# A change to a kernel

A Trainium2 kernel in raw Bass. Each change is traced through the code before it is run; then its result is given, and at the end why.

## The inputs

From the reference program:

~~~python
D_MODEL = 1024
BATCH = 1
SEQ = 512
DEPTH = 1
HEAD_DIM = 64
D_MIX = D_MODEL
D_MOBA = D_MIX // 2
D_RET = D_MIX - D_MOBA
N_HEADS_MOBA = D_MOBA // HEAD_DIM
N_HEADS_RET = D_RET // HEAD_DIM
N_PROJ = 3 * D_MOBA + 4 * D_RET
MOBA_BLOCK = 256
MOBA_TOPK = 3
Q_BLOCK = 128
RET_CHUNK = 256
REL_BUCKETS = 32
REL_MAX_DIST = 128
ROPE_BASE = 10000.0
D_FF = ((8 * D_MODEL // 3 + 255) // 256) * 256
CONV_WIDTH = 3
EPS = 1e-6
NEG = -1e30
kernel_name = 'hybrid_moba_retention_block'
_drawn_inputs = setup_inputs
def setup_inputs(seed: int = 0) -> dict:
    key = jax.random.key(seed)
    ks = jax.random.split(key, 12)
    L = DEPTH
    def nrm(k, shape, scale):
        return jax.random.normal(k, shape, jnp.float32) * scale
    return {
        'x': nrm(ks[0], (BATCH, SEQ, D_MODEL), 1.0),
        'norm_mix_pre': 1.0 + nrm(ks[1], (L, D_MODEL), 0.05),
        'w_in': nrm(ks[2], (L, D_MODEL, N_PROJ), D_MODEL ** -0.5),
        'rel_bias': nrm(ks[3], (REL_BUCKETS, N_HEADS_MOBA), 0.5),
        'w_out': nrm(ks[4], (L, D_MIX, D_MODEL), D_MIX ** -0.5),
        'norm_mix_post': 1.0 + nrm(ks[5], (L, D_MODEL), 0.05),
        'norm_ffn_pre': 1.0 + nrm(ks[6], (L, D_MODEL), 0.05),
        'w_up': nrm(ks[7], (L, D_MODEL, 2 * D_FF), D_MODEL ** -0.5),
        'conv_w': nrm(ks[8], (L, CONV_WIDTH, 2 * D_FF), CONV_WIDTH ** -0.5),
        'conv_b': nrm(ks[9], (L, 2 * D_FF), 0.02),
        'w_down': nrm(ks[10], (L, D_FF, D_MODEL), D_FF ** -0.5),
        'norm_ffn_post': 1.0 + nrm(ks[11], (L, D_MODEL), 0.05),
    }
def setup_inputs(seed=0):
    import zlib
    import numpy as np
    out = dict(_drawn_inputs(seed))
    spreads = {}
    factors = {'conv_b': 3.396}
    for name, (base, spread) in spreads.items():
        noise = np.random.default_rng([zlib.crc32(name.encode()), seed]).standard_normal(out[name].shape)
        drawn = base * np.exp(spread * noise) if base else spread * noise
        out[name] = __import__('jax').numpy.asarray(drawn.astype(out[name].dtype))
    for name, factor in factors.items():
        out[name] = (out[name] * factor).astype(out[name].dtype)
    return out
~~~

## The kernel

This version passes the check below. Parts that the changes do not touch are left out, as marked.

~~~python
import math
from contextlib import ExitStack
import concourse.bass as bass
import numpy as np
from concourse import mybir
F32 = mybir.dt.float32
F32R = mybir.dt.float32r
ALU = mybir.AluOpType
ACT = mybir.ActivationFunctionType
AX = mybir.AxisListType
P = 128
SEQ, D = 512, 1024
HD = 64
HEADS = 8
DMIX = HEADS * HD
PAIRS = HEADS // 2
DFF = 2816
FT = DFF // P
KT = D // P
ST = SEQ // P
EPS = 1e-6
BUCKETS, MAX_DIST = 32, 128
VEC = SEQ + P
GROUPS = [1, 0, 2, 4, 3, 5, 6]
KA, QA, VA, KR, QR, VR, GR = range(7)
NU = 7
OUT0 = NU * PAIRS
UP0 = OUT0 + 2 * KT
SWEEP = FT // 2
SLOTS = 4
PLAIN = 2
UP_WHEN = {1: 0, 2: 4, 7: 5, 4: 9, 6: 10, 5: 13, 3: 15}
_steady = sorted((7 * (i - PLAIN) + w, (p, i)) for i in range(PLAIN, SWEEP) for p, w in UP_WHEN.items())
_steady += [(at, ("plain", PLAIN - 1, j)) for j, at in enumerate((1, 2, 6, 8))]
_tail = [(5, SWEEP - 2), (4, SWEEP - 1), (3, SWEEP - 2), (6, SWEEP - 1), ("down", 0), ("down", 1),
         (5, SWEEP - 1), ("down", 2), ("down", 3), (3, SWEEP - 1)]
UP_UNITS = [("plain", 0, j) for j in range(4)] + [u for _, u in sorted(_steady, key=lambda e: e[0]) if u not in _tail] + _tail
UP_AT = {u: n for n, u in enumerate(UP_UNITS)}
EARLY_DOWN = 4
PLAIN_DONE = UP_AT["plain", PLAIN - 1, 3] + 1
UP_LOADS = {1: (0, 0), 4: (1, 1), 2: (0, 1)}
UP_ADDS = {7: (1, 0), 6: (1, 1), 3: (0, 1), 5: (1, 0)}
UP_NEXT = {1: 7, 7: 6, 6: 3, 4: 5}
DOWN0 = UP0 + len(UP_UNITS) - EARLY_DOWN
COUPLES = 6
DOWN_UNITS = [(1, 0), (1, 1), (1, 2), (5, 0), (1, 3), (5, 1), (6, 0), (1, 4), (5, 2), (1, 5), (5, 3),
              (6, 1), (5, 4), (6, 2), (5, 5), (6, 3), (4, 0), (6, 4), (4, 1), (6, 5), (4, 2), (4, 3),
              (3, 0), (4, 4), (4, 5), (3, 1), (3, 2), (3, 3), (3, 4), (7, 0), (3, 5), (7, 1), (7, 2),
              (7, 3), (7, 4), (7, 5), (2, 0), (2, 1), (2, 2), (2, 3), (2, 4), (2, 5)]
TAIL_UNITS = 3
DOWN_AT = {u: n for n, u in enumerate(DOWN_UNITS)}
CHAINS = {"x": ((1, (0, 0)), (5, (0, 1)), (6, (1, 1)), (4, (1, 0))),
          "y": ((3, (1, 1)), (7, (0, 1))),
          "z": ((2, (1, 0)),)}
STAGE = {p: (c, k) for c, stages in CHAINS.items() for k, (p, _) in enumerate(stages)}
BLOCK = {p: b for stages in CHAINS.values() for p, b in stages}
CHAIN_ORDER = [(STAGE[p][0], g) for p, g in DOWN_UNITS if STAGE[p][1] == 0]
RAWS = 6
F_EARLY = {(2, 5): (0,), (2, 7): (1,), (2, 8): (2,), (2, 9): (3,), (2, 10): (4,), (5, 9): (5,), ("down", 0): (6,),
           (5, 10): (7,), (3, 10): (8,)}
F_DIFF = {(2, 4): 0, (2, 6): 1, (5, 7): 2, (5, 8): 3}
F_SLOTS = 17
def shares_at(n):
    def upto(k):
        return min(9 if k < 10 else k + min(max(k - 11, 0) // 3, 6), len(DOWN_UNITS))
    return range(upto(n - 1), upto(n))
def pairs_of(g):
    return 2 if g < COUPLES - 1 else 1
def raw_of(n):
    p, g = DOWN_UNITS[n]
    return (4, 5, 3, 0, 2, 1)[CHAIN_ORDER.index((STAGE[p][0], g)) % RAWS]
def slot_of(n):
    if n < OUT0:
        return n % NU % SLOTS
    return (n - OUT0) % SLOTS
def down_n(k):
    return UP0 + UP_AT["down", k] if k < EARLY_DOWN else DOWN0 + k
def unit_of(n):
    if n < UP0:
        return ("in", n)
    return UP_UNITS[n - UP0] if n < UP0 + len(UP_UNITS) else ("down", n - DOWN0)
def raw_slot_of(n):
    kind, i = unit_of(n)[:2]
    if kind == "in":
        return slot_of(n)
    if kind == "down":
        return raw_of(i)
    if kind == "plain":
        return unit_of(n)[2]
    if kind == 2:
        return 5
    return (2, 3)[i % 2] if kind in (4, 5) else (4, 0, 1)[(i - PLAIN) % 3]
def is_added(n):
    kind, i = unit_of(n)[:2]
    return STAGE[DOWN_UNITS[i][0]][1] > 0 if kind == "down" else kind in UP_ADDS
def is_loaded(n):
    return not is_added(n)
def loads_of_slot(n):
    return sum(raw_slot_of(m) == raw_slot_of(n) and is_loaded(m) for m in range(n + 1))
def adds_of_slot(n):
    return sum(raw_slot_of(m) == raw_slot_of(n) and is_added(m) for m in range(n + 1))
def before_in_slot(n):
    return max((m for m in range(n) if raw_slot_of(m) == raw_slot_of(n)), default=None)
def freed_at(n):
    return max((m + 1 for m in range(n) if slot_of(m) == slot_of(n)), default=0)
POOL_TO = 1
def lo_count(n):
    if n < POOL_TO:
        return n + 1
    return n + 1 - POOL_TO
def at_turn(f, n, i, per_turn):
    if isinstance(i, int):
        return f(n + i * per_turn)
    a, b = f(n + per_turn), f(n + 2 * per_turn)
    return (b - a) * i + (2 * a - b)
def window(dram, head, rows):
    return bass.AP(dram, head * VEC, [[1, P], [VEC, rows], [1, SEQ]])
def build(nc, x, norm_mix_pre, w_in, rel_bias, w_out, norm_mix_post, norm_ffn_pre, w_up,
          conv_w, conv_b, w_down, norm_ffn_post, rotary, decay, onehot, out):
    ctx = ExitStack()
    with ctx:
        def sb(name, shape, dt=F32):
            return ctx.enter_context(nc.sbuf_tensor(name, shape, dt))
        def sem(name):
            return ctx.enter_context(nc.semaphore(name))
        xs = sb("xs", [P, ST, D])
        hT = sb("hT", [P, 2, KT, SEQ], F32R)
        yT = sb("yT", [P, 2, KT, SEQ], F32R)
        klA, klR = yT[:, :, PAIRS - 1, :], yT[:, :, KT - 1, :]
        ws = sb("ws", [P, SLOTS, 2, D], F32R)
        raw = sb("raw", [P, SLOTS, D])
        gains = sb("gains", [P, 2, D])
        ident = sb("ident", [P, P])
# ... lines 134 to 149 left out
        with ExitStack() as below:
            below.enter_context(nc.sbuf_tensor("rows_below", [P, (FT - 4) * SEQ], F32))
            fy = below.enter_context(nc.sbuf_tensor("fy", [P, 2, SEQ], F32R))
        work = sb("work", [P, 11776])
        with ExitStack() as mixer:
            qsA, ksA, qsR, ksR = [mixer.enter_context(nc.sbuf_tensor(name, [P, 2, SEQ], F32R))
                                  for name in ("qsA", "ksA", "qsR", "ksR")]
# ... lines 157 to 202 left out
        def raw_unit(n):
            c = raw_of(n)
            return (late[:, c - 4, :] if c >= 4 else raw[:, c, :])[:, 0:512 * pairs_of(DOWN_UNITS[n][1])]
# ... lines 206 to 223 left out
        def f_operand(n):
            p, g = DOWN_UNITS[n]
# ... lines 226 to 232 left out
        S_BANK, T_BANK, YA_BANK, YR_BANK = (2, 3), (4, 5), 6, 7
# ... lines 234 to 327 left out
        def _(sp):
            def load_x(s):
                sp.dma_start(xs[:, s, :], x[0, s * P:(s + 1) * P, :]).then_inc(x_loaded[s], 16)
            def load(n, i, per_turn, source, k_major=True):
# ... lines 332 to 338 left out
                dst = raw[:, c, :]
                if k_major:
                    dst = dst.rearrange("p (k n) -> p k n", n=source.shape[-1])
                sp.dma_start(dst, source).then_inc(raw_loaded[c], 16)
# ... lines 343 to 376 left out
            for n in range(UP0 + 4, UP0 + len(UP_UNITS)):
# ... lines 378 to 384 left out
            for n, (p, g) in enumerate(DOWN_UNITS):
# ... lines 386 to 399 left out
        def _(pool):
# ... lines 401 to 453 left out
            for i in range(PAIRS):
# ... lines 455 to 457 left out
                double_keys(ksA, aq_hi, aq_double, i)
# ... lines 459 to 476 left out
            for n, unit in enumerate(UP_UNITS):
# ... lines 478 to 485 left out
            for n, (p, g) in enumerate(DOWN_UNITS):
# ... lines 487 to 499 left out
        def _(pe):
            def three(dst, st_hi, st_lo, mv_hi, mv_lo, p, start, stop, onto=False):
                st, mv = ((st_hi, mv_hi), (st_hi, mv_lo), (st_lo, mv_hi))[p]
                return nc.tensor.matmul(dst, st, mv, start=start, stop=stop, skip_group_check=onto)
# ... lines 504 to 514 left out
            def column_unit(n, dst, m0, m1, part=slice(0, SEQ), finish=True):
                c = slot_of(n)
                for m in range(m0, m1):
                    k, p = divmod(m, 3)
                    cols = slice(k * P, (k + 1) * P)
                    ins = three(dst[:, part], ws[:, c, 0, cols], ws[:, c, 1, cols], hT[:, 0, k, part], hT[:, 1, k, part],
# ... lines 521 to 534 left out
                        pe.wait_ge(evacuated, 2 * i)
                    if j in (2, 3):
                        pe.wait_ge(aq_lo, 2 * i + (j - 1))
                    if j == 4:
                        pe.wait_ge(evacuated, 2 * i + 1)
                    if j == 5:
                        pe.wait_ge(cos_done, 2 * i + 1)
                    if j == 6 and not first:
                        pe.wait_ge(r_gated, i)
                column_unit(j, bank[UNIT_BANK[j]], m0, m1)
            def ret_values(k):
                pe.wait_ge(evacuated, 2 * k + 2)
                pe.wait_ge(a_probsT, 8 * k + 8)
                for t in range(ST):
                    ins = nc.tensor.transpose(bank[T_BANK[0]][:, t * P:(t + 1) * P], vR[:, t * P:(t + 1) * P], ident[:])
                ins.then_inc(vR_turned, 1)
            def ret_scores(k, u):
                h, mt = ret_block(u)
                if u == 0:
                    pe.wait_ge(rq_lo, 2 * k + 2)
                    pe.wait_ge(rq_double, 2 * k + 2)
                    pe.wait_ge(a_biased, 8 * k + 8)
                if u >= 2:
                    pe.wait_ge(r_decayed, 8 * k + u - 1)
                dst, tile, wide = bank[S_BANK[u % 2]][:, 0:width(mt)], slice(mt * P, (mt + 1) * P), slice(SEQ - width(mt), SEQ)
                nc.tensor.matmul(dst, ksR[:, h, tile], qsR[:, h, wide], start=True, stop=False)
                nc.tensor.matmul(dst, klR[:, h, tile], qsR[:, h, wide], start=False, stop=True).then_inc(r_scores, 1)
            def ret_mix(k):
                pe.wait_ge(vR_ready, k + 1)
                pe.wait_ge(gate_ready, k + 1)
                pe.wait_ge(r_decayed, 8 * k + 8)
                for mt in range(ST - 1, -1, -1):
                    for h in range(2):
                        ins = nc.tensor.matmul(bank[YR_BANK][HD * h:HD * h + HD, SEQ - width(mt):SEQ],
                                               vRrow[:, mt, HD * h:HD * h + HD], retp[:, h, packed(mt):packed(mt) + width(mt)],
                                               start=mt == 3, stop=mt == 0)
                ins.then_inc(r_pv, 1)
            def ret_rows(k):
                pe.wait_ge(r_copied, k + 1)
                for t in range(ST):
                    ins = nc.tensor.transpose(bank[YR_BANK][:, t * P:(t + 1) * P],
                                              centered[:, t * P:(t + 1) * P], ident[:])
                ins.then_inc(r_rows, 1)
            def ret_turn_out(k):
                pe.wait_ge(r_normed, k + 1)
                for t in range(ST):
                    ins = nc.tensor.transpose(bank[YR_BANK][:, t * P:(t + 1) * P],
                                              centered[:, t * P:(t + 1) * P], ident[:])
                ins.then_inc(r_turned, 1)
            def moba_values(i, first):
                pe.wait_ge(evacuated, 2 * i + 1)
                if first:
                    pe.wait_ge(bvec_ready, 2)
                    pe.wait_ge(conv_ready, 3)
                for t in range(ST):
                    ins = nc.tensor.transpose(bank[T_BANK[1]][:, t * P:(t + 1) * P], vA[:, t * P:(t + 1) * P], ident[:])
                ins.then_inc(vA_turned, 1)
            def moba_scores(i, u, first):
                h, qt = moba_block(u)
                if u == 0:
                    pe.wait_ge(aq_double, 2 * i + 2)
                    pe.wait_ge(aq_lo, 2 * i + 2)
                if u < 2 and not first:
                    pe.wait_ge(r_decayed, 8 * i)
                if u >= 2:
                    pe.wait_ge(a_biased, 8 * i + u - 1)
                dst, tile, wide = bank[S_BANK[u % 2]][:, 0:width(qt)], slice(qt * P, (qt + 1) * P), slice(SEQ - width(qt), SEQ)
                nc.tensor.matmul(dst, qsA[:, h, tile], ksA[:, h, wide], start=True, stop=False)
                nc.tensor.matmul(dst, qsA[:, h, tile], klA[:, h, wide], start=False, stop=True).then_inc(a_scores, 1)
            def moba_turn(i, u):
                qt = moba_block(u)[1]
                pe.wait_ge(a_probs, 8 * i + u + 1)
                if u < 2:
                    pe.wait_ge(vA_ready, i + 1)
                else:
                    pe.wait_ge(a_probsT, 8 * i + u - 1)
                for t in range(qt + 1):
                    ins = nc.tensor.transpose(bank[T_BANK[u % 2]][:, t * P:(t + 1) * P],
                                              probs[:, u % 4, t * P:(t + 1) * P], ident[:])
                ins.then_inc(a_turned, 1)
            def moba_mix(i, first):
                if not first:
                    pe.wait_ge(a_ylo, i)
                pe.wait_ge(a_probsT, 8 * i + 8)
                for kt in range(ST - 1, -1, -1):
                    for h in range(2):
                        ins = nc.tensor.matmul(bank[YA_BANK][HD * h:HD * h + HD, SEQ - width(kt):SEQ],
                                               vArow[:, kt, HD * h:HD * h + HD], probsT[h][:, kt, SEQ - width(kt):SEQ],
                                               start=kt == 3, stop=kt == 0)
                ins.then_inc(a_pv, 1)
            def mixer_turn(i, first):
                for r in range(6 if first else 0, 9):
                    project(i, r // 3, 8 * (r % 3), 8 * (r % 3) + 8)
                    if not first:
                        if r == 0:
                            ret_values(i - 1)
                        if r < 8:
                            ret_scores(i - 1, r)
                for u in range(12):
                    project(i, 3 + u // 3, 8 * (u % 3), 8 * (u % 3) + 8)
                    if u == 0:
                        if not first:
                            ret_mix(i - 1)
                        moba_values(i, first)
                    if u == 1 and not first:
                        ret_rows(i - 1)
                    if u == 7 and not first:
                        ret_turn_out(i - 1)
                    if u == 11:
                        moba_mix(i, first)
                    if u in (0, 2, 4, 6):
                        moba_scores(i, u, first)
                        moba_scores(i, u + 1, first)
                    if u in (3, 5, 7, 9):
                        moba_turn(i, u - 3)
                        moba_turn(i, u - 2)
            pe.wait_ge(ident_set, 2)
            warm(22)
            turn_rows(0)
            warm(2)
            turn_rows(1)
            warm(8)
            def term(n, p, part, first, last):
                c = slot_of(n)
                for k in range(KT):
                    cols = slice(k * P, (k + 1) * P)
                    ins = three(bank[n][:, part], ws[:, c, 0, cols], ws[:, c, 1, cols], hT[:, 0, k, part], hT[:, 1, k, part],
                                p, first and k == 0, last and k == KT - 1)
                return ins
            pe.wait_ge(h_hi, 4)
            pe.wait_ge(w_hi, 1)
            term(0, 0, FRONT, True, False)
            pe.wait_ge(h_lo, 4)
            term(0, 1, FRONT, False, False)
            pe.wait_ge(w_lo_pool, 1)
# ... lines 670 to 763 left out
            def up_product(n):
                p, i = UP_UNITS[n]
# ... lines 766 to 786 left out
                for r in range(2):
                    first = p == 1 or (p == 7 and r == 0)
                    if p in (7, 4):
                        dst = bank[y_bank(i)][:, 256 * r:256 * r + 256]
                    else:
                        dst = bank[x_pair(i)[r]][:, 0:256] if p == 2 else bank[x_pair(i)[r]][:, 256:512]
                    for k in range(4):
                        cols = slice(k * 256 + r * P, k * 256 + r * P + P)
                        for m in range(3):
                            ins = three(dst, ws[:, c, 0, cols], ws[:, c, 1, cols],
# ... lines 797 to 799 left out
            def down_rows(n, r):
                p, g = DOWN_UNITS[n]
# ... lines 802 to 810 left out
            def down_unit(n):
                p, g = DOWN_UNITS[n]
# ... lines 813 to 819 left out
            for n in range(4, len(UP_UNITS)):
                kind, i = UP_UNITS[n][:2]
                if kind == "plain":
                    j = UP_UNITS[n][2]
# ... lines 824 to 827 left out
                elif kind == "down":
                    if i == 0:
                        pe.wait_ge(gtap0, FT - 4)
                    if DOWN_UNITS[i] == (5, 0):
# ... lines 832 to 835 left out
            for n, (p, g) in enumerate(DOWN_UNITS[:-TAIL_UNITS]):
                if n < EARLY_DOWN:
                    continue
                if g == 0 and p == 6:
                    pe.wait_ge(p4_kept, SWEEP - PLAIN)
# ... lines 841 to 849 left out
            tail = range(len(DOWN_UNITS) - TAIL_UNITS, len(DOWN_UNITS))
# ... lines 851 to 859 left out
        def _(act):
# ... lines 861 to 915 left out
            def evacuate(i, j, dst):
                act.wait_ge(unit_done, at_turn(lambda n: n + 1, j, i, NU))
                nc.scalar.activation(dst, bank[UNIT_BANK[j]][:], ACT.Copy).then_inc(evacuated, 1)
# ... lines 919 to 932 left out
            def moba_stack(i, side, first):
# ... lines 934 to 936 left out
                stack_hi(bank[UNIT_BANK[KA + side]], ksA, qsA, side, aq_hi)
# ... lines 938 to 1077 left out
            def gate_gelu(i, r):
                act.wait_ge(gtap0, 2 * i + r + 1)
                nc.scalar.activation(ca[:, r, :], ca[:, r, :], ACT.Gelu_apprx_tanh).then_inc(gelu_done, 1)
# ... lines 1081 to 1088 left out
            def up_post(n):
                act.wait_ge(unit_done, UP0 + n + 1)
                if UP_UNITS[n][0] == "plain":
                    _, i, j = UP_UNITS[n]
                    if j % 2 == 0:
                        gate_tap2(i, j // 2, bank[UP_BANK[i][j]][:])
                    else:
                        value_tap2(i, j // 2, bank[UP_BANK[i][j]][:])
                        gate_gelu(i, j // 2)
                    return
                p, i = UP_UNITS[n]
# ... lines 1100 to 1120 left out
                if p == 6 and done and i < SWEEP - 1:
                    gate_gelu(i - 1, 0)
                if p == 2 and done >= 2:
                    gate_gelu(i - 2, 1)
                if p == 5:
                    value_tap2s(i)
                if (p, i) == ("down", 0):
                    gate_gelu(SWEEP - 2, 0)
                if (p, i) == ("down", 1):
                    gate_gelu(SWEEP - 2, 1)
            def f_hi_of(n):
                p, g = DOWN_UNITS[n]
# ... lines 1133 to 1135 left out
                elif m >= 3:
                    act.wait_ge(unit_done, UP0 + UP_AT[(1, 2, 7, 4, 6, 5, 3)[(m - 3) // 2], SWEEP - 1] + 1)
                elif 0 <= m < 2:
                    act.wait_ge(unit_done, UP0 + PLAIN_DONE)
                elif m < 0:
                    act.wait_ge(t_lo, 4)
                if p in (1, 4, 2):
                    act.wait_ge(f_ready, min(4 * g + 4, FT))
                if p == 5:
                    act.wait_ge(f_diff, g + 1)
                if p == 6:
                    act.wait_ge(f_sum2, g + 1)
                if p == 3:
                    act.wait_ge(f_sum4, g + 1)
                if p == 7:
                    act.wait_ge(f_sum3, g + 1)
                nc.scalar.activation(two(f_unit(n, 0), g), f_operand(n), ACT.Copy).then_inc(f_hi, 1)
            def down_hi(n):
                c, w = slot_of(down_n(n)), 512 * pairs_of(DOWN_UNITS[n][1])
                if is_added(down_n(n)):
                    act.wait_ge(raw_added[raw_of(n)], 16 * adds_of_slot(down_n(n)))
                else:
                    act.wait_ge(raw_loaded[raw_of(n)], 16 * loads_of_slot(down_n(n)))
                act.wait_ge(unit_done, freed_at(down_n(n)))
                nc.scalar.activation(ws[:, c, 0, 0:w], raw_unit(n), ACT.Copy).then_inc(w_hi, 1)
            def first_copy():
                act.wait_ge(f_ready, FT)
                for r in range(2):
                    act.wait_ge(first_half, 1) if r == 0 else act.wait_ge(unit_done, DOWN0 + DOWN_AT[1, COUPLES - 1] + 1)
                    nc.scalar.activation(first_sum[:, r, :], bank[DOWN_BANK[1][r]][:], ACT.Copy).then_inc(first_copied, 1)
            def fifth_copy():
                act.wait_ge(c11_done, SWEEP - PLAIN)
                act.wait_ge(unit_done, DOWN0 + DOWN_AT[5, COUPLES - 1] + 1)
                for r in range(2):
                    nc.scalar.activation(g_sum[:, r, :], bank[DOWN_BANK[5][r]][:], ACT.Copy).then_inc(fifth_copied, 1)
            SQUARES = ((0, 1), (1, 1), (2, 0), (2, 1), (3, 0), (3, 1), (0, 0), (1, 0))
            def block_square(k):
                s, half = SQUARES[k]
                if k < 6:
                    act.wait_ge(block_done, k + 1)
                    src = block_sum(s, half)
                else:
                    act.wait_ge(first_half, 7) if s == 0 else act.wait_ge(unit_done, DOWN0 + len(DOWN_UNITS))
                    src = bank[DOWN_BANK[2][s]][:]
                if k:
                    act.wait_ge(block_sq, k)
                nc.scalar.activation(djunk, src, ACT.Square, scale=D ** -0.5,
                                     accum_out=osum[:, ST + s, half:half + 1]).then_inc(block_sq, 1)
            def blocks_hi(m):
                act.wait_ge(t_sum, 8)
                if m == 0:
                    act.wait_ge(unit_done, UP0)
                p = (7, 4, 6, 5)[m]
                nc.scalar.activation(t_block(p, 0), tF[m], ACT.Copy).then_inc(t_hi, 1)
            AHEAD = 4
            for n in range(len(UP_UNITS)):
                if unit_of(UP0 + n + AHEAD)[0] == "down":
                    down_hi(unit_of(UP0 + n + AHEAD)[1])
                else:
                    up_split_hi(n + AHEAD)
                up_post(n)
                if n < 4:
                    blocks_hi(n)
                for m in F_EARLY.get(UP_UNITS[n], ()):
                    f_hi_of(m)
            last = {p: DOWN_AT[p, COUPLES - 1] for p in range(1, 8)}
            for n in range(AHEAD + EARLY_DOWN, len(DOWN_UNITS)):
                down_hi(n)
                if 1 <= n - AHEAD - EARLY_DOWN < 3:
                    gate_gelu(SWEEP - 1, n - AHEAD - EARLY_DOWN - 1)
                for m in shares_at(n):
                    f_hi_of(m)
                if n == last[1] + 4:
                    first_copy()
                if n == last[5] + 4:
                    fifth_copy()
                if n == last[3] + 5:
                    block_square(0)
                    block_square(1)
                if n == last[7] + 4:
                    block_square(2)
                    block_square(3)
                if n == last[7] + 5:
                    block_square(4)
                    block_square(5)
            block_square(6)
            block_square(7)
        @block.vector
        def _(dve):
            def f32(ap):
                return ap.bitcast(F32)
            def split_lo(n, i=0, per_turn=0):
                c = slot_of(n)
                dve.wait_ge(w_hi, at_turn(lambda m: m + 1, n, i, per_turn))
                nc.vector.tensor_tensor(ws[:, c, 1, :], raw[:, c, :], f32(ws[:, c, 0, :]), ALU.subtract).then_inc(w_lo, 1)
            def normed_rows(t):
                dve.wait_ge(rstd_done, t + 1)
                if t >= 2:
                    dve.wait_ge(h_turned, 2 * (t - 1))
                nc.vector.scalar_tensor_tensor(hrow[:, t % 2, :], xs[:, t % ST, :], rstd[:, t:t + 1],
                                               gains[:, 0, :], ALU.mult, ALU.mult).then_inc(h_rows, 1)
            def h_low(t):
                banks = H_BANK[t]
                s = t % ST
                for half in range(2):
                    dve.wait_ge(h_hi, 2 * t + half + 1)
                    if ST <= t < ST + 2:
                        dve.wait_ge(h_kept, 2 * (t - ST) + half + 1)
                    cols = (slice(None), slice(4 * half, 4 * half + 4), slice(s * P, (s + 1) * P))
                    nc.vector.tensor_tensor(hT[:, 1, 4 * half:4 * half + 4, s * P:(s + 1) * P],
                                            bank[banks[half]][:].rearrange("p (k c) -> p k c", k=4),
                                            f32(hT[:, 0, 4 * half:4 * half + 4, s * P:(s + 1) * P]),
                                            ALU.subtract).then_inc(h_lo, 1)
            dve.wait_ge(gains_loaded, 16)
            normed_rows(0)
            normed_rows(1)
            h_low(0)
            h_low(1)
            normed_rows(2)
            split_lo(1)
            normed_rows(3)
            h_low(2)
            h_low(3)
            dve.wait_ge(rot_loaded, 16)
            dve.wait_ge(low_cleared, 2)
            def gate_finish(k):
                dve.wait_ge(gate_tanh, k + 1)
                nc.vector.tensor_scalar(gate, gate, 0.5, 0.5, ALU.mult, ALU.add).then_inc(gate_sigmoid, 1)
                dve.wait_ge(gate_sigmoid, k + 1)
                nc.vector.tensor_tensor(gate, bank[UNIT_BANK[GR]][:], gate, ALU.mult).then_inc(gate_ready, 1)
            def stack_lo(src, keys, keys_lo, queries, side, signal):
                for h in range(2):
                    own, other = slice(HD * h, HD * h + HD), slice(HD * (1 - h), HD * (1 - h) + HD)
                    if side == 0:
                        ins = nc.vector.tensor_tensor(keys_lo[own, h, ::-1], src[own, :], f32(keys[own, h, ::-1]), ALU.subtract)
                    else:
                        ins = nc.vector.tensor_tensor(queries[other, h, :], src[own, :], f32(queries[own, h, :]), ALU.subtract)
                ins.then_inc(signal, 1)
            def moba_stack(i, side):
                dve.wait_ge(aq_hi, 2 * i + side + 1)
                stack_lo(bank[UNIT_BANK[KA + side]], ksA, klA, qsA, side, aq_lo)
# ... lines 1277 to 1471 left out
            def f_tiles(i):
                dve.wait_ge(gelu_done, 2 * i + 2)
                dve.wait_ge(vtap0, 2 * i + 2)
                nc.vector.tensor_tensor(fT[:, 2 * i:2 * i + 2, :], ca[:], cb, ALU.mult).then_inc(f_ready, 2)
# ... lines 1476 to 1483 left out
            def up_sum(n):
                p, i = UP_UNITS[n][:2]
                if p not in (6, 5, 3):
                    return
                done = i - PLAIN
                dve.wait_ge(unit_done, UP0 + n + 1)
                sums = both(x_pair(i), 256, 512)
                if p == 6:
                    dve.wait_ge(p4_kept, done + 1)
                    if done:
                        dve.wait_ge(vtap0, 2 * i)
                    nc.vector.tensor_tensor(vneg[:, :, 0:256], sums, kept4, ALU.add).then_inc(v_left, 1)
                if p == 5:
                    dve.wait_ge(p7_kept, done + 1)
                    nc.vector.tensor_tensor(vneg[:, :, 256:512], sums, kept7[done % 2], ALU.add).then_inc(v_right, 1)
                if p == 3:
                    c11(i)
            def up_post(n):
                p, i = UP_UNITS[n][:2]
                if p == "plain":
                    j = UP_UNITS[n][2]
                    src = bank[UP_BANK[i][j]][:]
                    if j % 2 == 0:
                        gate_taps(i, j // 2, src)
                    else:
                        value_taps(i, j // 2, src)
                        f_tile(i, j // 2)
                    return
                end = i == SWEEP - 1
                if p == 1 and i - 2 >= PLAIN:
                    value_row(i - 2, 0)
                if p == 4 and end:
                    value_row(i - 1, 0)
                if p == 3 and not end:
                    value_row(i, 1)
                if p == "down" and i >= 2:
                    value_row(SWEEP - 1, i - 2)
                if p == 4 and i > PLAIN and not end:
                    gate_row(i - 1, 0)
                if p == 6 and i > PLAIN:
                    gate_row(i - 1, 0 if end else 1)
                if (p, i) == ("down", 0):
                    gate_row(SWEEP - 2, 1)
                if p == 7 and i - 2 >= PLAIN:
                    f_tiles(i - 2)
                if (p, i) == ("down", 1):
                    f_tiles(SWEEP - 2)
            def value_row(i, r):
                value_taps(i, r, vneg[:, r, :])
            def gate_row(i, r):
                gate_taps(i, r, bank[x_pair(i)[r]][:])
            def block_sums(r):
                here = slice(r * P, (r + 1) * P)
                first, second = [bank[b][:].rearrange("p (k c) -> p k c", k=4) for b in H_BANK[ST + 2 + r]]
                t3, t4, t2n, t1n = [t[:, :, here] for t in tF]
                dve.wait_ge(h_kept, 2 * r + 2)
                dve.wait_ge(h_hi, 2 * (ST + 2 + r) + 2)
                nc.vector.tensor_tensor(t1n, hF[:, 0:4, here], first, ALU.subtract).then_inc(t_sum, 1)
                dve.wait_ge(t_sum, 4 * r + 1)
                nc.vector.scalar_tensor_tensor(t2n, second, -1.0, t1n, ALU.mult, ALU.subtract).then_inc(t_sum, 1)
                dve.wait_ge(t_sum, 4 * r + 2)
                nc.vector.scalar_tensor_tensor(t3, t2n, -1.0, hF[:, 0:4, here], ALU.mult, ALU.subtract).then_inc(t_sum, 1)
                nc.vector.scalar_tensor_tensor(t4, t2n, -1.0, hF[:, 4:8, here], ALU.mult, ALU.subtract).then_inc(t_sum, 1)
            def blocks_lo(m):
                p = (7, 4, 6, 5)[m]
                dve.wait_ge(t_hi, m + 1)
                nc.vector.tensor_tensor(t_block(p, 1), tF[m], f32(t_block(p, 0)), ALU.subtract).then_inc(t_lo, 1)
            def f_lo_of(n):
                p, g = DOWN_UNITS[n]
                dve.wait_ge(f_hi, n + 1)
                nc.vector.tensor_tensor(two(f_unit(n, 1), g), f_operand(n), f32(two(f_unit(n, 0), g)),
                                        ALU.subtract).then_inc(f_lo, 1)
                a11, a12, a21, a22 = f_block(g, 0, 0), f_block(g, 1, 0), f_block(g, 0, 1), f_block(g, 1, 1)
                if p == 5:
                    dve.wait_ge(f_lo, n + 1)
                    nc.vector.tensor_tensor(a11, a21, a11, ALU.add).then_inc(f_sum2, 1)
                if p == 6:
                    dve.wait_ge(f_lo, n + 1)
                    nc.vector.tensor_tensor(a21, a11, a12, ALU.subtract).then_inc(f_sum4, 1)
                if p == 4:
                    dve.wait_ge(f_lo, n + 1)
                    nc.vector.tensor_tensor(a22, a11, a22, ALU.subtract).then_inc(f_sum3, 1)
            def f_difference(g):
                dve.wait_ge(f_ready, min(4 * g + 4, FT))
                nc.vector.tensor_tensor(f_block(g, 0, 1), f_block(g, 1, 1), f_block(g, 0, 1), ALU.subtract).then_inc(f_diff, 1)
            def down_lo(n):
                c, w = slot_of(down_n(n)), 512 * pairs_of(DOWN_UNITS[n][1])
                dve.wait_ge(w_hi, down_n(n) + 1)
                nc.vector.tensor_tensor(ws[:, c, 1, 0:w], raw_unit(n), f32(ws[:, c, 0, 0:w]), ALU.subtract).then_inc(w_lo, 1)
            def rows_wait(p, r):
                if r == 0:
                    dve.wait_ge(first_half, 1 + sorted(range(1, 8), key=lambda q: DOWN_AT[q, COUPLES - 1]).index(p))
                else:
                    dve.wait_ge(unit_done, DOWN0 + DOWN_AT[p, COUPLES - 1] + 1)
            def e_sums():
                for r in range(2):
                    rows_wait(6, r)
                    dve.wait_ge(first_copied, r + 1)
                    nc.vector.tensor_tensor(e_sum[:, r, :], first_sum[:, r, :], bank[DOWN_BANK[6][r]][:],
                                            ALU.subtract).then_inc(e_done, 1)
            def g_sums():
                for r in range(2):
                    dve.wait_ge(fifth_copied, r + 1)
                    dve.wait_ge(e_done, r + 1)
                    nc.vector.tensor_tensor(g_sum[:, r, :], e_sum[:, r, :], g_sum[:, r, :], ALU.add).then_inc(g_done, 1)
            def e4_sums():
                for r in range(2):
                    rows_wait(4, r)
                    dve.wait_ge(g_done, r + 1)
                    nc.vector.tensor_tensor(e_sum[:, r, :], e_sum[:, r, :], bank[DOWN_BANK[4][r]][:],
                                            ALU.add).then_inc(e4_done, 1)
            def add_block(s, half, p, src):
                r = s % 2
                rows_wait(p, r)
                nc.vector.tensor_tensor(block_sum(s, half), src[:, r, :], bank[DOWN_BANK[p][r]][:],
                                        ALU.add).then_inc(block_done, 1)
            SQUARES = ((0, 1), (1, 1), (2, 0), (2, 1), (3, 0), (3, 1), (0, 0), (1, 0))
            def gain(s, half):
                dve.wait_ge(block_sq, SQUARES.index((s, half)) + 1)
                src = bank[DOWN_BANK[2][s]][:] if s < 2 and not half else block_sum(s, half)
                nc.vector.scalar_tensor_tensor(finished(s, half), src, -1.0 if half else 1.0,
                                               gains[:, 1, half * 512:half * 512 + 512],
                                               ALU.mult, ALU.mult).then_inc(down_gained, 1)
            def residual(s, half, gained):
                dve.wait_ge(d_rstd, (2, 3, 0, 1).index(s) + 1)
                dve.wait_ge(down_gained, gained)
                nc.vector.scalar_tensor_tensor(finished(s, half), finished(s, half), rstd[:, 12 + s:13 + s],
                                               xs[:, s, half * 512:half * 512 + 512],
                                               ALU.mult, ALU.add).then_inc(down_added, 1)
            for r in range(2):
                block_sums(r)
            AHEAD = 4
            for n in range(len(UP_UNITS)):
                up_sum(n)
                if unit_of(UP0 + n + AHEAD)[0] == "down":
                    down_lo(unit_of(UP0 + n + AHEAD)[1])
                else:
                    up_split_lo(n + AHEAD)
                up_post(n)
                if n < 4:
                    blocks_lo(n)
                if UP_UNITS[n] in F_DIFF:
                    f_difference(F_DIFF[UP_UNITS[n]])
                for m in F_EARLY.get(UP_UNITS[n], ()):
                    f_lo_of(m)
            last = {p: DOWN_AT[p, COUPLES - 1] for p in range(1, 8)}
            for n in range(AHEAD + EARLY_DOWN, len(DOWN_UNITS)):
                if n == last[6] + 4:
                    e_sums()
                    g_sums()
                down_lo(n)
                if n < AHEAD + EARLY_DOWN + 2:
                    gate_row(SWEEP - 1, n - AHEAD - EARLY_DOWN)
                if n == AHEAD + EARLY_DOWN + 2:
                    f_tiles(SWEEP - 1)
                    f_difference(COUPLES - 2)
                if n == AHEAD + EARLY_DOWN + 4:
                    f_difference(COUPLES - 1)
                for m in shares_at(n):
                    f_lo_of(m)
                if n == last[4] + 3:
                    e4_sums()
                    dve.wait_ge(gains3_loaded, 16)
                if n == last[3] + 4:
                    for r in range(2):
                        dve.wait_ge(g_done, r + 1)
                        add_block(r, 1, 3, g_sum)
                if n == last[3] + 5:
                    gain(0, 1)
                    gain(1, 1)
                if n == last[7] + 3:
                    for r in range(2):
                        dve.wait_ge(e4_done, r + 1)
                        add_block(2 + r, 0, 7, e_sum)
                        add_block(2 + r, 1, 7, g_sum)
                if n == last[7] + 4:
                    gain(2, 0)
                    gain(2, 1)
                if n == last[7] + 5:
                    gain(3, 0)
                    gain(3, 1)
            for r in range(2):
                residual(2 + r, 0, 2 * r + 3)
                residual(2 + r, 1, 2 * r + 4)
            gain(0, 0)
            residual(0, 1, 7)
            residual(0, 0, 7)
            gain(1, 0)
            residual(1, 1, 8)
            residual(1, 0, 8)
def rotary_table():
    inv = np.float32(10000.0) ** (-np.arange(0, HD, 2, dtype=np.float32) / np.float32(HD))
    ang = (np.arange(SEQ, dtype=np.float32)[None, :] * inv.astype(np.float32)[:, None]).astype(np.float64)
    cos = np.tile(np.cos(ang), (4, 1))
    sin = np.concatenate([-np.sin(ang), np.sin(ang)] * 2, axis=0)
    return np.stack([cos, sin], axis=1).astype(np.float32)
def decay_vectors():
    gamma = 1.0 - 2.0 ** (-5.0 - np.arange(HEADS, dtype=np.float64))
    dist = np.arange(VEC) - (P - 1)
    return np.where(dist >= 0, gamma[:, None] ** np.maximum(dist, 0), 0.0).astype(np.float32) * np.float32(HD ** -0.5)
def bucket_onehot():
    dist = np.arange(VEC) - (P - 1)
    exact = BUCKETS // 2
    far = np.maximum(dist, 1).astype(np.float64)
    large = exact + np.floor(np.log(far / exact) / math.log(MAX_DIST / exact) * (BUCKETS - exact) + 1e-9).astype(np.int64)
    bucket = np.where(dist < exact, dist, np.minimum(large, BUCKETS - 1))
    bucket = np.where(dist < 0, BUCKETS, bucket)
    return (np.arange(BUCKETS + 1)[:, None] == bucket[None, :]).astype(np.float32)
_INS = ["x", "norm_mix_pre", "w_in", "rel_bias", "w_out", "norm_mix_post", "norm_ffn_pre", "w_up",
        "conv_w", "conv_b", "w_down", "norm_ffn_post"]
def kernel(**inputs):
    import numpy as _np
    import concourse.bacc as _bacc
    from concourse import mybir as _mybir
    from concourse.bass_utils import run_bass_kernel_spmd as _run
    nc = _bacc.Bacc("TRN2", target_bir_lowering=False, num_devices=1)
    arrays, args = {}, []
    given = [(name, _np.ascontiguousarray(inputs[name])) for name in _INS]
    given += [("rotary", rotary_table()), ("decay", decay_vectors()), ("onehot", bucket_onehot())]
    for name, a in given:
        arrays[f"in_{name}_dram"] = a
        args.append(nc.dram_tensor(f"in_{name}_dram", a.shape, _mybir.dt.from_np(a.dtype), kind="ExternalInput").ap())
    args.append(nc.dram_tensor("out_0_dram", (1, SEQ, D), _mybir.dt.float32, kind="ExternalOutput").ap())
    build(nc, *args)
    r = _run(nc, [arrays], core_ids=[0])
    return r.results[0]["out_0_dram"]
~~~

## The check

Each version is built for the chip and then run in the instruction-level simulator with its race detector on. The run must end, and the outputs must be finite and agree with the reference within bounds. A version can fail by a data race, a semaphore race, a deadlock, NaN or inf, wrong values, a read of memory that it has not written, or a refusal by the build. The simulator fills memory that was never written with NaN and refuses most reads of bytes that still belong to an earlier tile. The race detector takes semaphore waits and drains, with what follows from them, as order. Queue order serves between TensorE's matmuls and transposes, except in the row-tile case below; on another engine it does not order a compute instruction's write after an earlier compute instruction's read, whatever the distance. It also counts as data races, when nothing orders them, two engines on one PSUM bank and 32-partition quadrant, reads included; two matmuls from different row tiles of one tiling mode into one bank and quadrant; and two Pool instructions in which different Q7 cores both read or both write the same 16 partitions, the cores being counted from each operand's start partition. A wait on an engine's compute instruction covers its earlier compute instructions. Most reads of SBUF or PSUM bytes last written under another tensor's name are refused, padding included.

## Change 1, to the kernel above

~~~diff
--- before.py
+++ after.py
@@ -599,7 +599,7 @@
                 if u >= 2:
                     pe.wait_ge(a_biased, 8 * i + u - 1)
                 dst, tile, wide = bank[S_BANK[u % 2]][:, 0:width(qt)], slice(qt * P, (qt + 1) * P), slice(SEQ - width(qt), SEQ)
-                nc.tensor.matmul(dst, qsA[:, h, tile], ksA[:, h, wide], start=True, stop=False)
+                nc.tensor.matmul(dst, qsA[:, h, tile.stop - 1:(tile.start - 1 if tile.start else None):-1], ksA[:, h, wide], start=True, stop=False)
                 nc.tensor.matmul(dst, qsA[:, h, tile], klA[:, h, wide], start=False, stop=True).then_inc(a_scores, 1)
             def moba_turn(i, u):
                 qt = moba_block(u)[1]
~~~

### Trace

1. The diff has one hunk, in `moba_scores`. The first of the two score matmuls changes its stationary operand from `qsA[:, h, tile]` to the same 128 columns with step -1. Touched: the reading of `qsA`, and PSUM `bank[S_BANK[u % 2]]` (banks 2 and 3) through the result. The moving operand, destination, flags, waits and the `a_scores` increment stay.

2. The slice arithmetic. `tile` is `slice(qt * P, (qt + 1) * P)`. For qt=0: stop-1 = 127, start is 0, so the end is None, giving columns 127..0. For qt=1: `[255:127:-1]`, columns 255..128. For qt=3: `[511:383:-1]`, columns 511..384. Each has 128 columns, so shape [128, 128] is kept and nothing leaves the tensor.

3. Is the operand legal? Its partitions still come from dim 0 with the row step; only a free dim step becomes -1. The kernel already builds negative steps on an F32R tensor: `keys[own, h, ::-1]`, used by VectorE. For the weight load, the Trainium skill's TensorE page gives a column step range of -1,023 to 1,024 for its fast form, so a negative column step is an ordinary thing there. No printed rule rejects -1. Start address is a multiple of 4 bytes for a 4-byte dtype.

4. Is any byte read before it is written or without a wait? The set of bytes is exactly the old set. At u=0 the waits are `aq_double >= 2 * i + 2` and `aq_lo >= 2 * i + 2`, both ahead of the first matmul; the second matmul reads the same `qsA` columns. Ordering for later overwrites also sees the same set. The instruction's place in the queue and the semaphore counts are unchanged, so race and deadlock suspicions close here.

5. The accumulation. `start=True, stop=False` writes `width(qt)` columns on 128 partitions, then `start=False, stop=True` adds onto the same `dst`. The destination is unchanged, so the written bits are set for every element that the second matmul adds to.

6. What does the matmul compute? It is `lhsT.T @ rhs`: output row m is stationary column m. In the second matmul row m is query qt*128 + m. In the first, after the change, row m is query qt*128 + 127 - m. For qt=0: row 0 holds query 127's high-key product plus query 0's low-key product; row 64 holds query 63 plus query 64; row 127 holds query 0 plus query 127. No row keeps its own query, since m = 127 - m has no integer solution.

7. Could reversed keys make this intended? Keys are stored reversed along the free dim, `keys_lo[own, h, ::-1]` from `src[own, :]`, and the moving operands, `ksA[:, h, wide]` in the first matmul and `klA[:, h, wide]` in the second, take the last `width(qt)` columns. That reversal orders output columns, not rows. `queries[other, h, :]` is written from `src[own, :]` without reversal, so queries stand in natural order. The reversal of rows has nothing upstream to cancel it.

8. Could something downstream cancel it? The bias comes through `window`, `[[1, P], [VEC, rows], [1, SEQ]]`: index partition + column, which with reversed keys is query minus key plus an offset. That fits natural rows only. `moba_turn` transposes `probs[:, u % 4, t * P:(t + 1) * P]` with `ident`, which keeps row order, and `moba_mix` writes output columns by query. The diff changes none of them. The softmax and mask lines are left out; a row flip there would break the second matmul's term.

9. How large is the error? `ksA` carries the high part of the keys, and the stacked `qsA` carries query high and low parts, so the first matmul is nearly the whole score. `klA` is only the correction. Hence attention weights of each query come from another query in its tile, with random independent scores. All 4 pairs, both heads and all four tiles are affected, which is half of the mixer's 1024 features entering `w_out`. That is far above split-rounding differences.

10. NaN? Scores stay of the same size, since they are the same numbers in other rows; the mask for each row still depends on position, so a row keeps its admitted keys. Finite values are expected.

11. Weighing: addresses, waits and accumulation close; the row permutation of the dominant term is certain on every schedule and nothing printed undoes it. The forecast is a completed run with finite, wrong outputs. The remaining risk is a builder objection to the negative step, which nothing printed supports.

Verdict before the run: it gives wrong values (chance of passing: 3 in 100).

### Result

The version was refused by the build.

~~~text
AssertionError: matmul: the stationary operand (lhsT) lowers to [[1024, 128], [-1, 128]], whose free dimension has a negative step; the compiler back end reads the stationary operand back to front, so lhsT cannot be reversed (the compiler back end: "RHS AP cannot have negative stride")
  line 499, in build: @block.tensor
  line 699, in _: mixer_turn(0, True)
  line 646, in mixer_turn: moba_scores(i, u, first)
  line 602, in moba_scores: nc.tensor.matmul(dst, qsA[:, h, tile.stop - 1:(tile.start - 1 if tile.start else None):-1], ksA[:, h, wide], start=True, stop=False)
~~~

## Why change 1 failed

Another version passed the same check. Against the failing version (the hunks that bear on the fault; 4 others are left out):

~~~diff
--- before.py
+++ after.py
@@ -599,7 +599,7 @@
                 if u >= 2:
                     pe.wait_ge(a_biased, 8 * i + u - 1)
                 dst, tile, wide = bank[S_BANK[u % 2]][:, 0:width(qt)], slice(qt * P, (qt + 1) * P), slice(SEQ - width(qt), SEQ)
-                nc.tensor.matmul(dst, qsA[:, h, tile.stop - 1:(tile.start - 1 if tile.start else None):-1], ksA[:, h, wide], start=True, stop=False)
+                nc.tensor.matmul(dst, qsA[:, h, tile], ksA[:, h, wide], start=True, stop=False)
                 nc.tensor.matmul(dst, qsA[:, h, tile], klA[:, h, wide], start=False, stop=True).then_inc(a_scores, 1)
             def moba_turn(i, u):
                 qt = moba_block(u)[1]
~~~

The build stops at the first matmul of `moba_scores`, reached from `mixer_turn(0, True)`. Its stationary operand is `qsA[:, h, tile.stop - 1:(tile.start - 1 if tile.start else None):-1]`. `qsA` is `[P, 2, SEQ]`, so one partition row is 2 × 512 = 1024 elements. Choosing one `h` and 128 columns in descending order gives `[[1024, 128], [-1, 128]]`: 128 partitions, then 128 elements at step -1. The slice end is handled correctly; only the sign of the step is refused.

The deciding rule comes from the message: the free dimension of lhsT must not have a negative step. The Trainium skill's TensorE page allows a column step from -1,023 to 1,024 as a condition of fast weight load. Read as covering this operand, that disagrees with the message, and the message decides this result.

The printed hunk of the repair restores `qsA[:, h, tile]`, whose free step is +1. That cures the refusal. It also removes a second fault by arithmetic (not run): row m of the first product would have belonged to query qt*128 + 127 - m, while the second product and the bias use query qt*128 + m. The passing version has neither fault.

On a chip. The build refuses this version, so no program exists and nothing reaches a chip.

The trace in hindsight. Step 3 went wrong. It asked whether the operand was legal and closed with "No printed rule rejects -1", which is the absence of a rule. Its two supports were weak. `keys[own, h, ::-1]` is an operand of VectorE instructions and shows nothing about a weight load. The step range was quoted from the conditions of fast weight load, which is on only for 128 weights and a dtype other than FP32; the step called it "an ordinary thing" without asking whether an F32R operand falls under it.

The printed code shows that the reversal is placed in the keys, which `moba_scores` takes as the moving operand, `ksA[:, h, wide]`, with a positive step, while the stationary `qsA[:, h, tile]` is also ascending. That makes a reversed stationary slice a kind of operand that no printed matmul had before. The rule itself stands only in the message.

Steps 6 to 8 worked out the wrong query rows soundly, but step 11 ranked that fault first, although a refusal by the build precedes any value.

To carry over. When a change reverses a slice passed to a matmul, first settle which operand it is: in a plain matmul such as this one, a stationary operand with a negative free step is refused by the build, before any question of values arises. A reversed operand of a VectorE instruction is no evidence that lhsT may be reversed.
